# A change to a kernel

A Trainium2 kernel in raw Bass. Each change is traced through the code before it is run; then its result is given, and at the end why.

## The inputs

From the reference program:

~~~python
D_MODEL = 1024
BATCH = 1
SEQ = 512
DEPTH = 1
DEC_BATCH = 8
DEC_SEQ = 1
PAST_LEN = 2048
PAGE_SIZE = 128
HEAD_DIM = 64
MIX_WIDTH = D_MODEL
SGU_GROUPS = (MIX_WIDTH // 2) // HEAD_DIM
ATT_HEADS = (MIX_WIDTH // 2) // HEAD_DIM
SGU_WIDTH = SGU_GROUPS * HEAD_DIM
ATT_WIDTH = ATT_HEADS * HEAD_DIM
PROJ_COLS = 2 * SGU_WIDTH + 3 * ATT_WIDTH
CHUNK = 128
BLOCK = 128
DILATED_PATTERNS = ((128, 1), (512, 4), (2048, 16))
MAX_WINDOW = 2048
ROPE_THETA = 10000.0
N_EXPERT_GROUPS = 4
EXPERTS_PER_GROUP = 8
N_EXPERTS = N_EXPERT_GROUPS * EXPERTS_PER_GROUP
EXPERT_TOP_K = 2
D_EXPERT = 128
EPS = 1e-6
kernel_name = "hybrid_sgu_dilated_attn_hmoe_step"
_drawn_inputs = setup_inputs
def setup_inputs(seed: int = 0) -> dict:
    key = jax.random.key(seed)
    ks = jax.random.split(key, 20)
    f32 = jnp.float32
    nrm = lambda k, shape, scale: jax.random.normal(k, shape, f32) * scale
    buf = min(MAX_WINDOW, PAST_LEN)
    return {
        "x_prompt": nrm(ks[0], (BATCH, SEQ, D_MODEL), 1.0),
        "x_sample": nrm(ks[1], (DEC_BATCH, DEC_SEQ, D_MODEL), 1.0),
        "cache_win_k": nrm(ks[2], (DEPTH, DEC_BATCH, buf, ATT_HEADS, HEAD_DIM), 1.0),
        "cache_win_v": nrm(ks[3], (DEPTH, DEC_BATCH, buf, ATT_HEADS, HEAD_DIM), 1.0),
        "ln1_g": 1.0 + nrm(ks[4], (DEPTH, D_MODEL), 0.02),
        "w_in": nrm(ks[5], (DEPTH, D_MODEL, PROJ_COLS), D_MODEL ** -0.5),
        "sgu_norm_g": 1.0 + nrm(ks[6], (DEPTH, SGU_GROUPS, HEAD_DIM), 0.02),
        "sgu_w": nrm(ks[7], (DEPTH, SGU_GROUPS, CHUNK, CHUNK), CHUNK ** -0.5),
        "sgu_b": 1.0 + nrm(ks[8], (DEPTH, SGU_GROUPS, CHUNK), 0.02),
        "w_out": nrm(ks[9], (DEPTH, MIX_WIDTH, D_MODEL), MIX_WIDTH ** -0.5),
        "ln2_g": 1.0 + nrm(ks[10], (DEPTH, D_MODEL), 0.02),
        "w_router_group": nrm(ks[11], (DEPTH, D_MODEL, N_EXPERT_GROUPS), D_MODEL ** -0.5),
        "b_router_group": nrm(ks[12], (DEPTH, N_EXPERT_GROUPS), 0.01),
        "w_router_expert": nrm(ks[13], (DEPTH, D_MODEL, N_EXPERTS), D_MODEL ** -0.5),
        "b_router_expert": nrm(ks[14], (DEPTH, N_EXPERTS), 0.01),
        "w_gate": nrm(ks[15], (DEPTH, N_EXPERTS, D_MODEL, D_EXPERT), D_MODEL ** -0.5),
        "w_up": nrm(ks[16], (DEPTH, N_EXPERTS, D_MODEL, D_EXPERT), D_MODEL ** -0.5),
        "w_down": nrm(ks[17], (DEPTH, N_EXPERTS, D_EXPERT, D_MODEL), D_EXPERT ** -0.5),
        "lnf_g": 1.0 + nrm(ks[18], (D_MODEL,), 0.02),
    }
def setup_inputs(seed=0):
    import zlib
    import numpy as np
    out = dict(_drawn_inputs(seed))
    spreads = {}
    factors = {'sgu_norm_g': 2.786, 'ln2_g': 2.704, 'b_router_expert': 5.683, 'lnf_g': 2.908}
    for name, (base, spread) in spreads.items():
        noise = np.random.default_rng([zlib.crc32(name.encode()), seed]).standard_normal(out[name].shape)
        drawn = base * np.exp(spread * noise) if base else spread * noise
        out[name] = __import__('jax').numpy.asarray(drawn.astype(out[name].dtype))
    for name, factor in factors.items():
        out[name] = (out[name] * factor).astype(out[name].dtype)
    return out
~~~

## The kernel

This version passes the check below. Parts that the changes do not touch are left out, as marked.

~~~python
from contextlib import ExitStack
import numpy as np
import concourse.bass as bass
from concourse import mybir
F32 = mybir.dt.float32
I32 = mybir.dt.int32
F16 = mybir.dt.float16
ALU = mybir.AluOpType
ACT = mybir.ActivationFunctionType
AX = mybir.AxisListType.X
P = 128
D = 1024
KD = D // P
SEQ = 512
NS = 8
NT = SEQ // P + 1
HEADS, HD = 8, 64
W = HEADS * HD
# ... lines 19 to 29 left out
ROWS = SEQ + NS
# ... lines 31 to 54 left out
def constants():
# ... lines 56 to 78 left out
    for k in range(2):
        for t in range(NT):
            at = C_VAL + 2 * (k * NT + t)
            c[:, at] = t * P + r - FAR
            c[:, at + 1] = k * ROWS + t * P + r - FAR
# ... lines 84 to 124 left out
TASKS = [(i, h) for i in range(4) for h in range(HEADS)]
# ... lines 126 to 134 left out
ROOM = [32 - 4 * (i + 1) for i, h in TASKS]
# ... lines 136 to 145 left out
def fill_of(n):
    return share_of(n + 1) if n + 1 < len(TASKS) else []
# ... lines 148 to 157 left out
TURN_AFTER = {28: ("sgu", 0), 29: ("sgu", 1), 30: ("sgu", 2), 31: ("sgu", 3)}
def build(nc, x_prompt, x_sample, cache_k, cache_v, ln1_g, w_in, sgu_g, sgu_wt, sgu_w, sgu_bt, sgu_b,
          w_out, ln2_g, w_router, b_router, w_gate, w_up, w_down, lnf_g, const,
          y_prompt, y_sample, k_prompt, v_prompt, k_sample, v_sample, sgu_v_sample):
    h2_dram = nc.dram_tensor("h2_rows", (ROWS, D), F32, kind="Internal").ap()
    q_dram = nc.dram_tensor("sample_q", (NS, W), F32, kind="Internal").ap()
    x2_dram = nc.dram_tensor("tokens_between", (ROWS, D), F32, kind="Internal").ap()
    y2_dram = nc.dram_tensor("expert_rows", (2 * ROWS, D), F32, kind="Internal").ap()
    with ExitStack() as ctx:
        def sb(name, shape, dt=F32):
            return ctx.enter_context(nc.sbuf_tensor(name, shape, dt))
        def sem(name):
            return ctx.enter_context(nc.semaphore(name))
# ... lines 171 to 175 left out
        ident = sb("ident", [P, P])
# ... lines 177 to 247 left out
        yrow = cut(wflat, 0, 2, D)
        rows = cut(big, 0, NT, 2, D)
        x_end, gain_end = cut(big, 12288, NT, D), big[:, 12288 + NT * D:12288 + (NT + 1) * D]
        xg = cut(hflat, 0, 2, D)
# ... lines 252 to 262 left out
        gvb = gv[:, 0:W]
# ... lines 264 to 296 left out
        gates_tmp = cut(wflat, 1536, 3, 2 * NT)
        slot_no = wflat[:, 1566:1566 + 2 * NT]
        tab = table.bitcast(I32)
        val_q = [cut(gv[:, :].bitcast(F16), 0, 2 * NT, 2, PAIRS),
                 cut(wflat[:, 0:1536].bitcast(F16), 0, 2 * NT, 2, TOTAL - PAIRS)]
        banks = [ctx.enter_context(nc.psum_tensor(f"bank{i}", [P, 512], F32)) for i in range(8)]
        acc, tp, sbk, ptb, ovb = banks[0:2], banks[2:4], banks[4:6], banks[6], banks[7]
        fin = ptb[:, 512 - 4 * NS:512]
        x_in = [sem(f"x_in{t}") for t in range(NT)]
        gain_in = sem("gain_in")
        ident_in, rope_in, mask_in, consts_in, gv_in, wt_in, wt_mask = [
            sem(n) for n in ("ident_in", "rope_in", "mask_in", "consts_in", "gv_in", "wt_in", "wt_masked")]
        w_loaded = [[sem(f"w_piece{i}_in_{place}") for i in range(PIECES)] for place in "ab"]
        kq_in = [sem(f"keys_and_q_in{i}") for i in range(2)]
        q_stored = sem("q_stored")
        v_in = [sem(f"v_in{i}") for i in range(2)]
        squares, h_ready = sem("squares"), sem("h_ready")
        tp_ready, tp_free_a, tp_free_d = sem("tp_ready"), sem("tp_free_scalar"), sem("tp_free_vector")
        turn_high, w_high, w_split, fin_high = sem("turn_high"), sem("w_high"), sem("w_split"), sem("fin_high")
        va_squared, va_sum, va_root = sem("va_squared"), sem("va_sum"), sem("va_root")
        acc_ready, free_d, free_a = sem("acc_ready"), sem("acc_free_vector"), sem("acc_free_scalar")
        q_ready, k_ready = sem("q_ready"), sem("k_ready")
# ... lines 319 to 327 left out
        sample_part, sample_part_copied, sample_sum, small_in = [
            sem(n) for n in ("sample_part", "sample_part_copied", "sample_sum", "small_in")]
        sq2, h2_ready, r_done = sem("sq2"), sem("h2_ready"), sem("router_done")
        gcol_in, wr_scaled, half_ms, times_gain = [sem(n) for n in ("gcol_in", "wr_scaled", "half_ms", "times_gain")]
        rms_inverse, logits_done = sem("rms_inverse"), sem("logits_done")
        h2w = [sem(f"h2_written{t}") for t in range(NT)]
        dv, dv_more = sem("vector_step"), sem("vector_step_more_rounds")
        gexp_in, gexp, eexp_in, eexp = sem("gexp_in"), sem("gexp"), sem("eexp_in"), sem("eexp")
        picks, ranks, onehots, tabs, tab_ready, flag_ready, cnt_ready = [
            sem(n) for n in ("picks", "ranks", "onehots", "tabs", "tab_ready", "flag_ready", "cnt_ready")]
        zeroed = sem("zeroed")
        half_turned, slots_ready, onehots_a = sem("half_turned"), sem("slots_ready"), sem("onehots_by_scalar")
        second_in = [sem(f"second_rows_in{i}") for i in range(2)]
        diags_set, rows_gated = sem("diags_set"), sem("rows_gated")
        gu_in = [sem(f"gate_up_in{i}") for i in range(SLOTS)]
        down_in = [sem(f"down_in{i}") for i in range(SLOTS)]
        gidx_copied, sidx_copied = sem("gidx_copied"), sem("sidx_copied")
        x_landed = [sem(f"x_landed{i}") for i in range(2)]
        y_landed = [sem(f"y_landed{i}") for i in range(2)]
        turned, xt_a, xt_d, gu_done, silu_done, hid_done, hid_turned, hid_copied, down_done, y_a, y_d = [
            sem(n) for n in ("turned", "x_copied_scalar", "x_copied_vector", "gate_up_done", "silu_done", "hid_done",
                             "hid_turned", "hid_copied", "down_done", "y_copied_scalar", "y_copied_vector")]
        out_k, out_v, out_s, y_out = sem("out_k"), sem("out_v"), sem("out_s"), sem("y_out")
        rows_in = [sem(f"rows_in{t}") for t in range(NT)]
        mixed, sq3, y_ready = sem("mixed"), sem("sq3"), sem("y_ready")
        x_stored, gain_back = sem("x_stored"), sem("gain_back")
        xp = x_prompt.rearrange("a (t p) d -> (a t) p d", p=P)
        xs = x_sample.rearrange("b a d -> (b a) d")
        w_in_v = w_in.rearrange("a (k p) n -> (a p) k n", p=P)
        w_out_v = w_out.rearrange("a (k p) n -> (a p) k n", p=P)
        gate_v = [w[0].rearrange("e (p k) f -> p e (k f)", k=KD) for w in (w_gate, w_up)]
        down_v = w_down[0].rearrange("e p n -> p e n")
        yp = y_prompt.rearrange("a (t p) d -> (a t) p d", p=P)
        ys = y_sample.rearrange("b a d -> (b a) d")
        def free_wait(eng, n):
            if n >= 2:
# ... lines 364 to 371 left out
        def dram_rows(table, t):
            return table[t * P:t * P + rows_of(t), :]
        def gate_up_load(sp, j, m):
            sp.dma_start(places[j % SLOTS][:, m], gate_v[m][:, 2 * j:2 * j + 2, :]).then_inc(gu_in[j % SLOTS], 16)
        def down_load(sp, j):
            sp.dma_start(places[j % SLOTS][:, 2], down_v[:, 2 * j:2 * j + 2, :]).then_inc(down_in[j % SLOTS], 16)
        def read_rows(sp, t, k):
# ... lines 379 to 384 stand in the diff
            sp.dma_start(x[:, 0, :], xp[0]).then_inc(x_in[0], 16)
            sp.dma_start(gain[:, :], ln1_g.partition_broadcast(P)).then_inc(gain_in, 16)
            def load_w(n):
                if n == 4:
                    sp.wait_ge(self_s, 1)
                    sp.wait_ge(tp_ready, TURN[("k", NT - 2)] + 1)
                    sp.wait_ge(out_k, 32)
# ... lines 392 to 412 left out
            def load_q(b):
                sp.dma_start(qb[:, b % 2, :], q_dram[b].partition_broadcast(P)).then_inc(kq_in[b % 2], 16)
# ... lines 415 to 421 left out
            load_w(0)
            sp.dma_start(x[0:NS, NT - 1, :], xs).then_inc(x_in[NT - 1], 16)
            for t in range(2, NT - 1):
                sp.dma_start(x[:, t, :], xp[t]).then_inc(x_in[t], 16)
            sp.dma_start(cos[:, :, :], const[:, C_ROPE:C_ROPE + NT * HD].rearrange("p (t n) -> p t n", t=NT)).then_inc(rope_in, 16)
            sp.dma_start(sin[:, :, :], const[:, C_ROPE + NT * HD:C_LTRI].rearrange("p (t n) -> p t n", t=NT)).then_inc(rope_in, 16)
            sp.dma_start(small[:, :], const[:, C_M100:C_END]).then_inc(small_in, 16)
            load_k(0)
            load_w(1)
            load_k(1)
            sp.dma_start(gvb, sgu_g.partition_broadcast(P)).then_inc(gv_in, 16)
            sp.dma_start(mask, const[:, C_MASK:C_MASK + 4 * P]).then_inc(mask_in, 16)
            sp.dma_start(ltri[:, :], const[:, C_LTRI:C_LTRI + P]).then_inc(consts_in, 16)
            sp.dma_start(iota[:, :], const[:, C_IOTA:C_IOTA + TOTAL]).then_inc(consts_in, 16)
            by_chunk = w_router.rearrange("p k n -> (p k) n").rearrange("(c p) n -> p c n", p=P)
            sp.dma_start(wr[:, :, :], by_chunk).then_inc(consts_in, 16)
            sp.dma_start(gcol[:, :], ln2_g.rearrange("(c p) -> p c", p=P), allow_slow_non_contiguous=True).then_inc(gcol_in, 16)
            sp.dma_start(rbias[:, :], b_router.partition_broadcast(P)).then_inc(consts_in, 16)
            sp.dma_start(bcol[:, :], sgu_bt).then_inc(consts_in, 16)
            sp.dma_start(w00[:, :], sgu_w.partition_broadcast(NS)).then_inc(consts_in, 16)
            sp.dma_start(b0[:, :], sgu_b.partition_broadcast(NS)).then_inc(consts_in, 16)
# ... lines 443 to 455 left out
            sp.dma_start(wt[:, :, :], sgu_wt).then_inc(wt_in, 16)
# ... lines 457 to 464 left out
            sp.wait_ge(masked_s, len(TASKS))
            sp.wait_ge(s_ready, len(TASKS))
# ... lines 467 to 489 left out
            def store_x(t):
                left(sp, ("out", 2 * t + 1))
                sp.dma_start(dram_rows(x2_dram, t), x[0:rows_of(t), t, :]).then_inc(x_stored, 16)
# ... lines 493 to 497 left out
            sp.wait_ge(x_stored, 16 * NT)
# ... lines 499 to 527 left out
                reload_down(j, j + 1 - SLOTS)
            more = sp.value_load(flag[0:1, 0:1], min_val=0, max_val=1)
            with sp.If(more > 0):
                with sp.Fori(PAIRS, TOTAL - PAIRS + 1, PAIRS) as base:
                    for j in range(PAIRS):
                        reload(base, j)
                for b in range(2):
                    sp.wait_ge(y_landed[b], 8 * TOTAL)
            sp.wait_ge(down_done, PAIRS - 6)
            for t in READ_ORDER:
                sp.dma_start(x_end[0:rows_of(t), t, :], dram_rows(x2_dram, t)).then_inc(x_in[t], 16)
            sp.dma_start(gain_end, lnf_g.partition_broadcast(P)).then_inc(gain_back, 16)
            for b in range(2):
                sp.wait_ge(y_landed[b], 8 * PAIRS)
            for t in (NT - 1,) + BY_VECTOR:
                for k in range(2):
                    read_rows(sp, t, k)
            for k in range(2):
                for t in BY_PE:
                    read_rows(sp, t, k)
            for i, t in enumerate(LAST_ORDER[:-1]):
                sp.wait_ge(y_ready, i + 1)
                sp.dma_start(yp[t] if t < NT - 1 else ys, x_end[0:rows_of(t), t, :]).then_inc(y_out, 16)
# ... lines 551 to 556 left out
        def _(pool):
# ... lines 558 to 574 left out
            pool.wait_ge(wt_in, 16)
            nc.gpsimd.affine_select(out=wt[:, :, :], in_=wt[:, :, :], compare_op=ALU.is_ge, fill=0.0, base=0,
                                    pattern=[[0, HEADS], [1, P]], channel_multiplier=-1).then_inc(wt_mask, 1)
            pool.wait_ge(va_ready, NT)
            pool.dma_start(sgu_v_sample.rearrange("a b t h d -> (a b t) (h d)"), vn[0:NS, 4, :]).then_inc(out_s, 16)
            left(pool, ("v", NT - 1))
            pool.dma_start(vp, vv[:, 0:4, :]).then_inc(out_v, 16)
            pool.dma_start(v_sample.rearrange("a b t h d -> (a b t) (h d)"), vv[0:NS, 4, :]).then_inc(out_v, 16)
            for at, t in enumerate(OUT_ORDER):
                pool.wait_ge(h2_ready, at + 1)
# ... lines 585 to 591 stand in the diff
            def gather(n, b, first=False):
                if not first:
                    pool.wait_ge(turned, n - 1)
                index = tab[:, n:n + 1] if isinstance(n, int) else idxg[:, b:b + 1]
                if not isinstance(n, int):
# ... lines 597 to 603 stand in the diff
                index = tab[:, n + TOTAL:n + TOTAL + 1] if isinstance(n, int) else idxs[:, b:b + 1]
                if not isinstance(n, int):
                    nc.gpsimd.tensor_copy(index, tab[:, bass.ds(n + TOTAL, 1)]).then_inc(sidx_copied, 1)
                    pool.wait_ge(sidx_copied, n - (PAIRS - 1))
                pool.wait_ge(y_a, n + 1)
                pool.wait_ge(y_d, n + 1)
                nc.gpsimd.indirect_dma_start(
                    out=y2_dram, out_offset=bass.IndirectOffsetOnAxis(ap=index, axis=0),
                    in_=yrow[:, b, :], in_offset=None,
# ... lines 613 to 619 stand in the diff
                    if j >= 2 or not isinstance(base, int):
                        pool.wait_ge(y_landed[j % 2], base * 8 + 16 * (j // 2))
                    scatter(base + j, j % 2)
                for b in range(2):
                    pool.wait_ge(y_landed[b], base * 8 + 8 * PAIRS)
            work(0)
            pool.wait_ge(flag_ready, 1)
# ... lines 627 to 634 left out
        def _(act):
            act.dma_start(ident[:, :], const[:, C_IDENT:C_IDENT + P]).then_inc(ident_in, 16)
# ... lines 637 to 688 left out
            def copy_entry_part(kind):
                n = ENTRY_PARTS.index(kind)
                act.wait_ge(sample_part, n + 1)
                nc.scalar.activation(entry_partial, (ovb if kind == "va" else sbk[0])[:, :],
# ... lines 693 to 733 left out
            def exps(n):
                width = P * (TASKS[n][0] + 1)
# ... lines 736 to 739 left out
            def copy_pt(n):
                width = P * (TASKS[n][0] + 1)
                act.wait_ge(p_turned, n + 1)
                if n >= 2:
                    act.wait_ge(pv_done, n // 2)
                nc.scalar.activation(pt_sb[:, n % 2, 0:width], ptb[:, 0:width], ACT.Copy).then_inc(pt_copied, 1)
# ... lines 746 to 749 left out
            def turn_head(kind, t):
                act.wait_ge(acc_ready, UNIT[("u", t)] + 1)
                turn_split((kind, t), hT[:, 0, 0:4, cols(t)])
            def copy_part(half):
                n = UNIT[("part", half)]
                act.wait_ge(acc_ready, n + 1)
                nc.scalar.activation(partial[half], acc[n % 2][:, :], ACT.Copy).then_inc(free_a, 1)
            exps(0)
            exps(1)
            copy_unit(("v", 0), vv[:, 0, :])
            for n in range(len(TASKS)):
                if n > 0 and TASKS[n][1] == 0:
                    high_att(TASKS[n][0] - 1)
                copy_pt(n)
                if n + 2 < len(TASKS):
                    exps(n + 2)
                for kind, t in finished_in(n):
                    if kind == "part":
                        act.wait_ge(prods, NS)
                        copy_part(t)
                    elif kind != "mix":
                        copy_unit((kind, t), (vv if kind == "v" else uu)[0:rows_of(t), t, :])
                if n in SPLIT_AFTER:
                    split_high(*SPLIT_AFTER[n])
                if n in TURN_AFTER:
                    turn_head(*TURN_AFTER[n])
                if n == 7:
                    act.wait_ge(sall_ready, 1)
                    nc.scalar.activation(sall, sall, ACT.Exp, bias=stat[0:64, 11:12],
                                         accum_out=stat[0:64, 12:13]).then_inc(sexp, 1)
            high_att(NT - 2)
            act.wait_ge(fin_ready, 1)
            nc.scalar.activation(hT[:, 0, 4:8, cols(NT - 1)], fin.rearrange("p (c b) -> p c b", c=4),
                                 ACT.Copy, scale=H_UP).then_inc(fin_high, 1)
            turn_head("sgu", NT - 1)
            split_high(6, 3)
            act.wait_ge(h_ready, NT)
            act.dma_start(gain[:, :], ln2_g.partition_broadcast(P)).then_inc(gain_in, 16)
            def square2(t, half):
# ... lines 789 to 794 left out
                nc.scalar.activation(sbk[half][0:n, :], x[0:n, t, cols_], ACT.Square, scale=D ** -0.5,
# ... lines 796 to 850 left out
            def copy_x(n, b):
                act.wait_ge(half_turned, n + 1)
                nc.scalar.activation(xT[:, b, 0:4, :], sbk[0][:, :].rearrange("p (k c) -> p k c", k=4),
# ... lines 854 to 860 left out
            def copy_y(n, b, first=False):
# ... lines 862 to 864 left out
                nc.scalar.activation(yrow[:, b, 0:512], (acc, tp)[b][0][:, :], ACT.Copy).then_inc(y_a, 1)
            def work(base):
                copy_x(base, 0)
                for j in range(PAIRS):
# ... lines 869 to 871 left out
                    if j >= 1:
                        copy_y(base + (j - 1), (j - 1) % 2, isinstance(base, int) and j <= 2)
# ... lines 874 to 909 left out
        def _(dve):
# ... lines 911 to 933 left out
            dve.wait_ge(gain_in, 16)
# ... lines 935 to 981 left out
            dve.wait_ge(rope_in, 32)
# ... lines 983 to 1006 left out
            def add_mask(n):
                i, h = TASKS[n]
                width = P * (i + 1)
                dve.wait_ge(s_ready, n + 1)
                if n >= 4:
                    dve.wait_ge(p_turned, n - 3)
                V.tensor_tensor_reduce(out=sp_sb[:, n % 4, 0:width], in0=sbk[n % 2][:, 0:width],
                                       in1=mask[:, (3 - i) * P:4 * P], scale=-SCALE, scalar=3.0e38,
                                       op0=ALU.add, op1=ALU.min, accum_out=negm[:, n:n + 1]).then_inc(masked_s, 1)
            def scale_p(n):
                width = P * (TASKS[n][0] + 1)
# ... lines 1018 to 1026 left out
            def va(t):
# ... lines 1028 to 1034 left out
                step(V.reciprocal(y8, r8))
                ins = V.scalar_tensor_tensor(out=inverse_times.rearrange("p (h n) -> p h n", h=HEADS),
                                             in0=z.rearrange("p (h n) -> p h n", h=HEADS), scalar=UNDO,
                                             in1=y8.unsqueeze(2).to_broadcast([n, HEADS, HD]),
                                             op0=ALU.mult, op1=ALU.mult)
                if whole:
                    ins.then_inc(free_d, 1)
                    dve.wait_ge(free_d, evacuated(UNIT[("va", t)])[1])
                else:
                    step(ins)
                V.tensor_tensor(vn[0:n, t], inverse_times, gvb[0:n], ALU.mult).then_inc(va_ready, 1)
            dve.wait_ge(gv_in, 16)
            for t in range(NT):
                va(t)
                if t < PIECES:
                    split_low(3, t)
                if t == 0:
                    own_scores()
                elif t == 1:
                    dve.wait_ge(mask_in, 16)
                    dve.wait_ge(self_s, 1)
                    add_mask(0)
                    add_mask(1)
            def g8(v):
                return v.unsqueeze(2).to_broadcast([v.shape[0], HEADS, HD])
            def h8(v):
                return v.rearrange("p (h n) -> p h n", h=HEADS)
            R = NS * HEADS
            def sample_scores():
                dve.wait_ge(st_ready, 1)
# ... lines 1065 to 1071 left out
            def sample_probs():
# ... lines 1073 to 1076 left out
                V.tensor_scalar(diag, ident[0:R, 0:R], sall[:, NPAT * P:], None, ALU.mult).then_inc(sp_ready, 1)
# ... lines 1078 to 1092 left out
                                                  op0=ALU.add, op1=ALU.mult)
                last.then_inc(free_d, 1)
            def low_head(kind, t):
                low((kind, t), hT[:, :, 0:4, cols(t)])
            us, vs_ = uu[0:NS, 4], vn[0:NS, 4]
            tmp8 = sqt[0:NS]
            add_mask(2)
            scale_p(0)
            scale_p(1)
            for n in range(len(TASKS)):
                if n > 0 and TASKS[n][1] == 0:
                    low_att(TASKS[n][0] - 1)
                if n + 3 < len(TASKS):
                    add_mask(n + 3)
                for kind, t in finished_in(n):
                    if kind == "mix":
                        if t == 0:
                            left(dve, ("u", NT - 2))
                        mix(t)
                if n + 2 < len(TASKS):
                    scale_p(n + 2)
                if n in SPLIT_AFTER:
                    split_low(*SPLIT_AFTER[n])
                if n in TURN_AFTER:
                    low_head(*TURN_AFTER[n])
                if n in (0, 2):
                    sum_prod(6 + n // 2)
                if n == 12:
                    dve.wait_ge(consts_in, 112)
                    V.tensor_copy(before_h, ltri[:, :])
                    V.tensor_copy(iota_h[:, 0:CAP], iota[:, 0:CAP])
                    V.tensor_scalar(iota_h[:, CAP:P], iota[:, CAP:P], float(ODD - CAP), None, ALU.add)
                    dve.wait_ge(gcol_in, 16)
                    V.tensor_tensor(wr[:, :, :], wr[:, :, :], gcol[:, :].unsqueeze(2).to_broadcast([P, KD, NG + NE]),
                                    ALU.mult).then_inc(wr_scaled, 1)
                if n == 7:
                    dve.wait_ge(small_in, 16)
                    sample_scores()
                if n == 9:
                    sample_probs()
                if n == 11:
                    sample_columns()
                if n == 14:
                    step(V.tensor_tensor(h8(tmp8), h8(vs_), g8(w00[:, :]), ALU.mult))
                    step(V.tensor_tensor(h8(tmp8), h8(tmp8), g8(b0[:, :]), ALU.add))
            left(dve, ("u", NT - 1))
            V.tensor_tensor(us, us, tmp8, ALU.mult).then_inc(sgu_s_ready, 1)
            dve.wait_ge(sample_pv, 4)
            V.tensor_tensor(h8(masked), h8(tp[0][:, :]), g8(hm2), ALU.mult).then_inc(heads_masked, 1)
            low_att(NT - 2)
            dve.wait_ge(fin_high, 1)
            V.scalar_tensor_tensor(out=hT[:, 1, 4:8, cols(NT - 1)], in0=fin.rearrange("p (c b) -> p c b", c=4),
                                   scalar=H_UP, in1=hT[:, 0, 4:8, cols(NT - 1)],
                                   op0=ALU.mult, op1=ALU.subtract).then_inc(fin_copied, 1)
            low_head("sgu", NT - 1)
# ... lines 1148 to 1184 left out
            dve.wait_ge(gain_in, 32)
# ... lines 1186 to 1298 left out
            for i, t in enumerate(BY_PE):
                for k in range(2):
                    V.tensor_scalar(gate_diag[:, i, k], ident[:, :], gates[:, k, t:t + 1], None, ALU.mult).then_inc(diags_set, 1)
            def copy_x(n, b):
                dve.wait_ge(turned, n + 1)
                V.tensor_copy(xT[:, b, 4:8, :], sbk[1][:, :].rearrange("p (k c) -> p k c", k=4)).then_inc(xt_d, 1)
# ... lines 1305 to 1307 left out
            def copy_y(n, b, first=False):
# ... lines 1309 to 1311 left out
                V.tensor_copy(yrow[:, b, 512:1024], (acc, tp)[b][1][:, :]).then_inc(y_d, 1)
            def work(base):
                copy_x(base, 0)
                for j in range(PAIRS):
# ... lines 1316 to 1318 left out
                    if j >= 1:
                        copy_y(base + (j - 1), (j - 1) % 2, isinstance(base, int) and j <= 2)
                    if EARLY_ROWS <= j + 1 < PAIRS - 1:
                        copy_x(base + (j + 2), j % 2)
                copy_y(base + (PAIRS - 1), 1)
            work(0)
            more = dve.value_load(flag[0:1, 0:1], min_val=0, max_val=1)
            with dve.If(more > 0):
                for b in range(2):
                    dve.wait_ge(y_landed[b], 8 * PAIRS)
                more_tables()
                with dve.Fori(PAIRS, TOTAL - PAIRS + 1, PAIRS) as base:
                    work(base)
            dve.wait_ge(gain_back, 16)
            def add_rows(t):
                n = rows_of(t)
                xt = x_end[0:n, t, :]
                dve.wait_ge(x_in[t], 32)
                dve.wait_ge(rows_in[t], 32)
                step(V.scalar_tensor_tensor(out=xt, in0=rows[0:n, t, 0], scalar=gates[0:n, 0, t:t + 1], in1=xt,
                                            op0=ALU.mult, op1=ALU.add))
                V.scalar_tensor_tensor(out=xt, in0=rows[0:n, t, 1], scalar=gates[0:n, 1, t:t + 1], in1=xt,
                                       op0=ALU.mult, op1=ALU.add).then_inc(mixed, 1)
            def inverse3(t):
# ... lines 1343 to 1346 left out
            def final_norm(t):
                n = rows_of(t)
                v, xt = inverse3(t), x_end[0:n, t, :]
                V.scalar_tensor_tensor(out=xt, in0=xt, scalar=v, in1=gain_end[0:n, :],
                                       op0=ALU.mult, op1=ALU.mult).then_inc(y_ready, 1)
            def final_norm_banks(t, signals):
                v = inverse3(t)
                for half in range(2):
                    at = slice(half * 512, (half + 1) * 512)
                    ins = V.scalar_tensor_tensor(out=x_end[:, t, at], in0=(acc, tp)[BY_PE.index(t)][half][:, :],
                                                 scalar=v, in1=gain_end[:, at], op0=ALU.mult, op1=ALU.mult)
                    if half == 1 or signals == 2:
                        ins.then_inc(y_ready, 1)
            dve.wait_ge(gain_back, 16)
            add_rows(NT - 1)
            add_rows(0)
            final_norm(NT - 1)
            add_rows(2)
            final_norm(0)
            final_norm(2)
            final_norm_banks(1, 1)
            final_norm_banks(3, 2)
        @block.tensor
        def _(pe):
            T = nc.tensor
            def turns(unit, parts):
# ... lines 1373 to 1378 left out
                for c, src in enumerate(parts):
                    ins = T.transpose(tp[bank][:, c * m:(c + 1) * m], src, ident[0:m, 0:m])
# ... lines 1381 to 1383 left out
            def warm_up(count):
                for i in range(count):
                    T.matmul(sbk[1][:, 0:P], ones[:, :], ones[:, :], start=True, stop=True)
            def turn_h(t):
                if t == ENTRY[0]:
                    pe.wait_ge(ident_in, 16)
# ... lines 1390 to 1406 left out
            def three_passes(out, tokens, k, place, columns, rows=None):
                for high_low, part in ((0, 0), (0, 1), (1, 0)):
                    ins = T.matmul(out, (hT if rows is None else rows)[:, high_low, k if rows is None else k - 4, tokens],
# ... lines 1410 to 1421 left out
            def by_quarters(out, group):
                for i, (high_low, part) in enumerate(((0, 0), (0, 1), (1, 0))):
                    for j in range(2):
                        for g in range(4):
                            ins = T.matmul(out[32 * g:32 * g + NS, :], hT[:, high_low, 2 * g + j, SEQ:SEQ + NS],
# ... lines 1427 to 1429 left out
            def entry_part(kind):
# ... lines 1431 to 1436 left out
                by_quarters(ovb if kind == "va" else sbk[0], n).then_inc(sample_part, 1)
            def entry_sum(kind):
# ... lines 1439 to 1446 left out
                T.matmul((tp[0] if kind == "va" else ovb)[0:NS, :], fold, entry_partial,
                         start=True, stop=True).then_inc(sample_sum, 1)
            pe.wait_ge(ones_set, 1)
            for c in range(4):
                for bank in (sbk[0], ovb):
                    T.matmul(bank[:, c * P:(c + 1) * P], ones[:, :], ones[:, :], start=True, stop=True)
# ... lines 1453 to 1474 left out
            def scores(c):
# ... lines 1476 to 1480 left out
                for odd in range(2):
                    r = slice(64 * odd, 64 * odd + 64)
                    T.matmul(sbk[odd][:, 0:P * (i + 1)], qT[r, chunk, i * P:(i + 1) * P],
                             kT[r, chunk, 0:P * (i + 1)], start=True, stop=True).then_inc(s_ready, 1)
            def turn_p(n):
# ... lines 1486 to 1488 left out
                for j in range(TASKS[n][0] + 1):
                    ins = T.transpose(ptb[:, j * P:(j + 1) * P], sp_sb[:, n % 4, j * P:(j + 1) * P], ident[:, :])
                ins.then_inc(p_turned, 1)
            def pv(c):
# ... lines 1493 to 1498 left out
                for j in range(i + 1):
                    for odd in range(2):
                        h = 2 * chunk + odd
                        ins = T.matmul(ovb[64 * odd:64 * odd + 64, chunk * P:(chunk + 1) * P],
# ... lines 1503 to 1506 left out
            def turn_scores():
# ... lines 1508 to 1510 left out
                for p_ in range(NPAT):
                    T.transpose(tp[0][0:R, p_ * P:(p_ + 1) * P], sT[:, p_, :], ident[:, :])
                T.matmul(tp[0][0:R, 384:392], bindT, stat[0:NS, 32:40], start=True, stop=True).then_inc(st_ready, 1)
            def turn_probs():
                pe.wait_ge(sp_ready, 1)
                for p_ in range(NPAT):
                    T.transpose(tp[1][:, p_ * R:(p_ + 1) * R], sall[:, p_ * P:(p_ + 1) * P], ident[0:R, 0:R])
                T.matmul(tp[1][0:NS, NPAT * R:(NPAT + 1) * R], bind, diag, start=True, stop=True).then_inc(stb_ready, 1)
            def sample_values(n):
# ... lines 1520 to 1524 left out
                for p_ in range(NPAT):
                    for g in range(2):
                        rows = 32 * (2 * g + (n + p_) % 2)
                        ins = T.matmul(tp[0][rows:rows + 32, :], ptm[:, p_, g, 32 * n:32 * n + 32], vr[:, g, p_, :],
                                       start=n == 0 and p_ < 2, stop=n == 3 and p_ > 0)
                if n == 0:
                    for g in range(2):
                        ins = T.matmul(tp[0][64 * g:64 * g + 32, :], own[:, 32 * g:32 * g + 32], vv[0:NS, NT - 1, :],
                                       start=False, stop=False)
                ins.then_inc(sample_pv, 1)
            def mix(j):
                u = UNIT[("mix", j)]
                free_wait(pe, u)
                if j == 0:
                    pe.wait_ge(wt_mask, 1)
                    pe.wait_ge(va_ready, NT)
                for g in range(2):
                    ins = T.matmul(acc[u % 2][:, g * 256:(g + 1) * 256], wt[:, 2 * j + g, :],
# ... lines 1543 to 1549 left out
            def quarters_sum(what, unit):
# ... lines 1551 to 1553 left out
                T.matmul(acc[u % 2][0:NS, :], fold, partial[what], start=True, stop=True).then_inc(acc_ready, 1)
            def fill(kind, t, part):
# ... lines 1556 to 1558 left out
                if kind == "sum":
                    pe.wait_ge(consts_in, 112)
# ... lines 1561 to 1572 left out
            def turn_head(kind, t):
                left(pe, ("mix", 3))
                turns((kind, t), quarter(uu[:, t]))
# ... lines 1576 to 1602 left out
            for n in range(len(TASKS)):
                turn_p(n)
                if n == len(TASKS) - 1:
                    project_out(0, 0, range(4))
                if n % 2 == 1 and n + 3 < len(TASKS):
# ... lines 1608 to 1612 left out
                if n in TURN_AFTER:
                    turn_head(*TURN_AFTER[n])
# ... lines 1615 to 1618 left out
            def router(t, half):
# ... lines 1620 to 1628 left out
                for k in range(4 * half, 4 * half + 4):
                    ins = T.matmul((ptb, ovb)[at % 2][0:n, 0:36], src[:, k, 0:n], wr[:, k, :],
# ... lines 1631 to 1638 left out
            for c in range(4):
                ins = T.matmul(fin[:, c * NS:(c + 1) * NS], masked[:, c * P:(c + 1) * P], bind4, start=True, stop=True)
# ... lines 1641 to 1677 left out
            def keep_on(count):
                for i in range(count):
                    T.matmul(sbk[1][:, 0:2 * P], before_h, half_consts[:, :, :], start=True, stop=True)
# ... lines 1681 to 1685 left out
            for k in range(2):
                T.matmul(acc[0][:, 0:NT * NE], before_h, picked[k], start=k == 0, stop=False)
            for t in range(NT - 1):
                later = NT - 1 - t
                for k in range(2):
                    ins = T.matmul(acc[0][:, (t + 1) * NE:NT * NE], ones[:, :],
# ... lines 1692 to 1695 left out
            def table_sums(part, a, b):
                m = b - a
                for kt in range(2 * NT):
# ... lines 1699 to 1703 left out
                    ins = T.matmul(tp[part][:, 0:2 * m], onehot_p[0:n, kt, :], val_q[part][0:n, kt, :, :],
                                   start=kt == 0, stop=kt == 2 * NT - 1)
                ins.then_inc(tabs, 1)
            wait_turned_out(pe, TURNS[-1])
            table_sums(0, 0, PAIRS)
            for a in range(2 * NT):
                ins = T.matmul(acc[1][:, 256:256 + NE], ones[:, :], O[:, a, :], start=a == 0, stop=a == 2 * NT - 1)
            ins.then_inc(cnt_ready, 1)
            keep_on(30)
            def turn_x(n, b, first=False):
                pe.wait_ge(x_landed[b], gathered(n, b))
                if not first:
# ... lines 1716 to 1722 stand in the diff
            def gate_up(base, j):
                n, b, slot = base + j, j % 2, j % SLOTS
                pe.wait_ge(xt_a, n + 1)
                pe.wait_ge(gu_in[slot], base * (2 * LOADS[slot]) + 32 * (j // SLOTS + 1))
                for k in range(KD):
                    if k == 4:
                        pe.wait_ge(xt_d, n + 1)
                    for e in range(2):
                        ins = T.matmul((ptb, ovb)[b][e * CAP:(e + 1) * CAP, 0:2 * FE], xT[:, b, k, e * CAP:(e + 1) * CAP],
                                       places[slot][:, 0:2, e, k * FE:(k + 1) * FE], start=k == 0, stop=k == KD - 1)
                ins.then_inc(gu_done, 1)
            def turn_hidden(n, b):
                pe.wait_ge(hid_done, n + 1)
                T.transpose((ptb, ovb)[b][:, 2 * FE:2 * FE + P], hid[:, b], ident[:, :]).then_inc(hid_turned, 1)
            def down(base, j):
# ... lines 1738 to 1740 left out
                if j >= 2 or not isinstance(base, int):
                    pe.wait_ge(y_a, n - 1)
                    pe.wait_ge(y_d, n - 1)
                for half in range(2):
                    for e in range(2):
                        ins = T.matmul((acc, tp)[b][half][e * CAP:(e + 1) * CAP, :], hidT[:, b, e * CAP:(e + 1) * CAP],
                                       places[slot][:, 2, e, half * 512:(half + 1) * 512], start=True, stop=True)
                ins.then_inc(down_done, 1)
            def work(base):
                turn_x(base, 0, isinstance(base, int))
                for j in range(PAIRS):
# ... lines 1752 to 1756 left out
                    if isinstance(base, int) and j == 0:
# ... lines 1758 to 1776 left out
            for i, t in enumerate(BY_PE):
                pe.wait_ge(x_in[t], 32)
                for half in range(2):
                    T.matmul((acc, tp)[i][half][:, :], ident[:, :], x_end[:, t, half * 512:(half + 1) * 512],
# ... lines 1781 to 1783 left out
            for k in range(2):
                for i, t in enumerate(BY_PE):
                    pe.wait_ge(rows_in[t] if k == 0 else second_in[i], 16)
                    for half in range(2):
                        ins = T.matmul((acc, tp)[i][half][:, :], gate_diag[:, i, k], rows[:, t, k, half * 512:(half + 1) * 512],
                                       start=False, stop=k == 1)
                        if k == 1:
                            ins.then_inc(rows_gated, 1)
def scattered(n, b):
    return (n - b) * 8
def gathered(n, b):
    return (n - b) * 8 + 16
LOADS = [len(range(slot, PAIRS, SLOTS)) for slot in range(SLOTS)]
def last_use(j):
    return SLOTS if j >= SLOTS else j + PAIRS - range(j, PAIRS, SLOTS)[-1]
def kernel(**inputs):
    import concourse.bacc as bacc
    from concourse.bass_utils import run_bass_kernel_spmd
    a = {k: np.asarray(v) for k, v in inputs.items()}
    sgu_w = a["sgu_w"][0]
    feeds = {
        "x_prompt": a["x_prompt"], "x_sample": a["x_sample"],
# ... lines 1806 to 1809 left out
        "sgu_bt": a["sgu_b"][0].T, "sgu_b0": a["sgu_b"][0, :, 0],
# ... lines 1811 to 1813 left out
        "w_gate": a["w_gate"], "w_up": a["w_up"], "w_down": a["w_down"], "lnf_g": a["lnf_g"],
# ... lines 1815 to 1831 left out
~~~

## The check

Each version is built for the chip and then run in the instruction-level simulator with its race detector on. The run must end, and the outputs must be finite and agree with the reference within bounds. A version can fail by a data race, a semaphore race, a deadlock, NaN or inf, wrong values, a read of memory that it has not written, or a refusal by the build. The simulator fills memory that was never written with NaN and refuses most reads of bytes that still belong to an earlier tile. The race detector takes semaphore waits and drains, with what follows from them, as order. Queue order serves between TensorE's matmuls and transposes, except in the row-tile case below; on another engine it does not order a compute instruction's write after an earlier compute instruction's read, whatever the distance. It also counts as data races, when nothing orders them, two engines on one PSUM bank and 32-partition quadrant, reads included; two matmuls from different row tiles of one tiling mode into one bank and quadrant; and two Pool instructions in which different Q7 cores both read or both write the same 16 partitions, the cores being counted from each operand's start partition. A wait on an engine's compute instruction covers its earlier compute instructions. Most reads of SBUF or PSUM bytes last written under another tensor's name are refused, padding included.

## Change 1, to the kernel above

~~~diff
--- before.py
+++ after.py
@@ -379,6 +379,8 @@
             at, n = k * ROWS + t * P, rows_of(t)
             landed = second_in[BY_PE.index(t)] if k == 1 and t in BY_PE else rows_in[t]
             sp.dma_start(rows[0:n, t, k], y2_dram[at:at + n, :]).then_inc(landed, 16)
+        def gathered_rows(n, b):
+            return yrow[:, 1, :] if isinstance(n, int) and n == 2 else xg[:, b, :]
         block = ctx.enter_context(nc.Block())
         @block.sync
         def _(sp):
@@ -585,7 +587,8 @@
                 pool.dma_start(h2_dram[t * P:t * P + rows_of(t), :], h2n[at % 3][0:rows_of(t), :]).then_inc(h2w[t], 16)
             pool.wait_ge(acc_ready, len(UNITS))
             nc.gpsimd.memset(xg[:, :, :], 0.0).then_inc(zeroed, 1)
-            pool.wait_ge(zeroed, 1)
+            nc.gpsimd.memset(yrow[:, 1, :], 0.0).then_inc(zeroed, 1)
+            pool.wait_ge(zeroed, 2)
             for t in range(NT):
                 pool.wait_ge(h2w[t], 16)
             pool.wait_ge(tab_ready, 1)
@@ -597,7 +600,7 @@
                     nc.gpsimd.tensor_copy(index, tab[:, bass.ds(n, 1)]).then_inc(gidx_copied, 1)
                     pool.wait_ge(gidx_copied, n - (PAIRS - 1))
                 nc.gpsimd.indirect_dma_start(
-                    out=xg[:, b, :], out_offset=None, in_=h2_dram,
+                    out=gathered_rows(n, b), out_offset=None, in_=h2_dram,
                     in_offset=bass.IndirectOffsetOnAxis(ap=index, axis=0),
                     bounds_check=n + (ROWS - 1), oob_is_err=False).then_inc(x_landed[b], 16)
             def scatter(n, b):
@@ -613,7 +616,7 @@
                     bounds_check=n + (2 * ROWS - 1), oob_is_err=False).then_inc(y_landed[b], 16)
             def work(base):
                 for j in range(4):
-                    gather(base + j, j % 2, isinstance(base, int) and j < 2)
+                    gather(base + j, j % 2, isinstance(base, int) and j < 3)
                 for j in range(PAIRS):
                     if j + 4 < PAIRS:
                         gather(base + (j + 4), j % 2)
@@ -1716,7 +1719,7 @@
                     pe.wait_ge(xt_a, n)
                     pe.wait_ge(xt_d, n)
                 for k in range(KD):
-                    ins = T.transpose(sbk[k // 4][:, (k % 4) * P:(k % 4 + 1) * P], xg[:, b, k * P:(k + 1) * P], ident[:, :])
+                    ins = T.transpose(sbk[k // 4][:, (k % 4) * P:(k % 4 + 1) * P], gathered_rows(n, b)[:, k * P:(k + 1) * P], ident[:, :])
                     if k == 3:
                         ins.then_inc(half_turned, 1)
                 ins.then_inc(turned, 1)
~~~

### Trace

1. The hunks, in order.
 - A new helper `gathered_rows(n, b)` returns `yrow[:, 1, :]` for the static n == 2, otherwise `xg[:, b, :]`.
 - Pool gains `memset(yrow[:, 1, :], 0.0)`, and its wait becomes `zeroed` ≥ 2.
 - The gather's destination goes through the helper, still incrementing `x_landed[b]`.
 - `work` passes `first` for j < 3, so gather 2 loses its `turned` wait.
 - The PE transposes in `turn_x` read through the helper.

2. Which bytes are `yrow[:, 1, :]`? `yrow = cut(wflat, 0, 2, D)` covers wflat columns 0 to 2047, so row 1 is columns 1024 to 2047. Three other views printed here share them. `val_q[1]` sits in `wflat[:, 0:1536]`. `gates_tmp = cut(wflat, 1536, 3, 2 * NT)` is columns 1536 to 1565. `slot_no = wflat[:, 1566:1566 + 2 * NT]` is columns 1566 to 1575. The new memset therefore covers all of `gates_tmp` and `slot_no`, and columns 1024 to 1535 of `val_q[1]`.

3. When does the memset run? Ahead of it Pool waits for `h2_ready` up to NT, issues the h2 stores, then does `pool.wait_ge(acc_ready, len(UNITS))`. The old memset of xg follows, then the new one. The waits on `h2w[t]` and `pool.wait_ge(tab_ready, 1)` come after both memsets. Nothing printed in front of the memset concerns routing.

4. When are `gates_tmp` and `slot_no` used? Gates follow from the router logits, and slots follow from the cumulative counts that PE accumulates in `acc[0][:, 0:NT * NE]` with `before_h` and `ones`. Both come after the router has consumed its rows. `acc_ready` at its last value and `h2_ready` at NT say only that the projections and the second norm are done. The routing writes are therefore later work, or concurrent with the memset. The writing lines themselves are left out; the names, the shapes and the place in the dataflow only suggest their stage.

5. Does anything put those routing writes after the memset? The only signal of the memset is `zeroed`, and the only printed wait on it is Pool's own `pool.wait_ge(zeroed, 2)`. Pool's later products, the gathers and `x_landed`, come after `tab_ready`; if all the routing is done by then, they cannot order it behind the memset. In the other direction, `tab_ready` is awaited only after the memset. So the Pool write to columns 1536 to 1575 and the routing accesses there have no order either way. In the old scheme `yrow` was first written by `copy_y`.

6. Are the earlier weight reads of wflat closed? The `acc_ready` wait covers PE's projection matmuls, so that side closes for PE readers.

7. Next, `x_landed`. Gather 0 and gather 2 both increment `x_landed[0]` by 16. Before, gather 2 ran `pool.wait_ge(turned, 1)`, and PE reaches `turned` 1 only after its own wait `x_landed[0]` ≥ `gathered(0, 0)` = 16. Now gathers 0, 1 and 2 are issued with no wait among them. Two transfers are in flight on one semaphore. The Trainium skill's DMA page says that engines finish independently and that a later transfer's early increments can fill an earlier one's count. PE's wait for 16 can be met by a mixture, so turn 0 may read rows not yet landed. That is a semaphore race, not closed by any printed line. Gather 3 still waits `turned` ≥ 2, and gather 4 waits 3.

8. Is turn 2's read of `yrow[:, 1, :]` safe against `copy_y(1, 1)`? The vector half of the copy follows `copy_x(2)` only if the work order places it earlier; `EARLY_ROWS` and several loop lines are left out, so this stays undecided. Scatter 1 reads after `y_a` and `y_d`. Legality is unremarkable: an SBUF float32 memset on Pool, an SBUF gather destination, an SBUF transpose source. No space is added.

9. Weighing. Two faults stand. The memset against the routing scratch in wflat is met first, while gates and slots are being computed, before `tab_ready`. It is unordered whatever the schedule. The `x_landed[0]` semaphore race comes afterwards, once the gathers are issued. The forecast is that the detector reports a data race on wflat columns 1024 to 1575 first, with the semaphore race as the alternative should an unseen line order the scratch.

Verdict before the run: it fails with a data race (chance of passing: 3 in 100).

### Result

The version failed with a semaphore race.

~~~text
SemaphoreRace: PE (I-4915) waits for semaphore $226 x_landed0 >= 16, which can be met by Pool (I-511) (incremented it to 16) and also by Pool (I-517) (incremented it to 32): on hardware the wait may pass after either.
~~~

## Trying a fix

Step 7 found this: PE waits for x_landed0 at 16; Pool I-511 is gather 0, and I-517, reaching 32, is gather 2. Gather 2 needs a wait for gather 0's landing; step 5's memset also needs ordering, through diags_set.

~~~diff
--- before.py
+++ after.py
@@ -588,10 +588,14 @@
             pool.wait_ge(acc_ready, len(UNITS))
             nc.gpsimd.memset(xg[:, :, :], 0.0).then_inc(zeroed, 1)
-            nc.gpsimd.memset(yrow[:, 1, :], 0.0).then_inc(zeroed, 1)
-            pool.wait_ge(zeroed, 2)
+            pool.wait_ge(zeroed, 1)
             for t in range(NT):
                 pool.wait_ge(h2w[t], 16)
             pool.wait_ge(tab_ready, 1)
             def gather(n, b, first=False):
+                if isinstance(n, int) and n == 2:
+                    pool.wait_ge(diags_set, 2 * len(BY_PE))
+                    nc.gpsimd.memset(yrow[:, 1, :], 0.0).then_inc(zeroed, 1)
+                    pool.wait_ge(zeroed, 2)
+                    pool.wait_ge(x_landed[0], 16)
                 if not first:
                     pool.wait_ge(turned, n - 1)
~~~

Gather 2's increment now follows the 16 that turn 0 counts, and gather 2 still needs no turned wait. The memset follows the gate diagonals. Those diagonals precede copy_x, so no cycle shows. No count or space total changes. A left-out Scalar access to wflat, or a copy_y(1) ahead of copy_x(2) in left-out lines, remains the risk; both look unlikely. Chance of passing: 84 in 100.

The patched version passed the check.

The run confirms that the patched version passes, not on a chip. Pool's wait for `x_landed[0]` at 16 cures the reported fault but gives up the overlap of gathers 0 and 2. The memset's move, of which the text before the patch says that it "also needs ordering", rests on left-out lines and was not tested alone. The `diags_set` wait may be more order than needed, and holds back gather 2 and Pool's later work.

## Why change 1 failed

For a wait for at least a count, an increment that it did not count is safe when it is ordered after the wait, or after the increments that it counted; in the failing version gather 2's increment is ordered after neither. Before the change, `pool.wait_ge(turned, n - 1)` in `gather` protected turn 0's wait, because turn 0 increments `turned` only after that wait. A chip could be harmed: the rule on early engine completions that step 7 takes from the Trainium skill's DMA page means that turn 0 could read rows of `xg[:, 0, :]` not yet landed (not run).

The trace in hindsight. Step 7 had the reported fault. Step 5 went wrong by stating an unproved fault as settled, and step 9 by ranking it above that one. Step 5 said of the routing accesses that they "have no order either way", and step 9 called that "unordered whatever the schedule". Yet step 4 had recorded that "The writing lines themselves are left out". An absence of printed waits was taken as an absence of order, where the place should have stayed undecided.

The runs do not settle it. The failing version's message names only the semaphore race, and the patched version moved the memset behind a `diags_set` wait in the same try, so its pass does not show that the old place was a fault.

The code already decided the rest: `j < 3`, two increments on `x_landed[0]`, and the wait at `gathered(0, 0)` = 16 are all printed.

Step 2 also took `val_q[1]` to reach column 1535, though that is only the end of the region it is cut from.

To carry over. When a wait in front of a DMA is dropped, check that its increment is still ordered after every wait that does not count it, or after the increments which that wait counts. Rank a race whose lines are all printed above one whose other party is not shown.
